# A change to a kernel

A Trainium2 kernel in raw Bass. Each change is traced through the code before it is run; then its result is given, and at the end why.

## The inputs

From the reference program:

~~~python
D_MODEL = 1024
BATCH = 1
SEQ = 256
DEPTH = 2
POOL_WINDOWS = (2, 4, 8, 16)
POOL_GROUPS = len(POOL_WINDOWS)
POOL_GROUP_DIM = D_MODEL // POOL_GROUPS
POOL_WIDTH = POOL_GROUPS * POOL_GROUP_DIM
ATTN_GROUPS = ((128, 1), (512, 4), (2048, 16))
HEADS_PER_GROUP = 4
N_HEADS = HEADS_PER_GROUP * len(ATTN_GROUPS)
HEAD_DIM = D_MODEL // 8
ATTN_WIDTH = N_HEADS * HEAD_DIM
ATTN_OUT = HEADS_PER_GROUP * HEAD_DIM
Q_BLOCK = 64
NEG_INF = -1e30
N_BUCKETS = 32
MAX_DISTANCE = 1024
D_FF = ((8 * D_MODEL // 3 + 255) // 256) * 256
CONV_WIDTH = 3
EPS = 1e-6
SPLITS = [int(s) for s in np.cumsum([POOL_WIDTH, ATTN_WIDTH, ATTN_WIDTH, ATTN_WIDTH, D_MODEL])]
IN_WIDTH = POOL_WIDTH + 3 * ATTN_WIDTH + 2 * D_MODEL
DEPTH_2 = 1
GRID_W = 64
CTX_LEN = 256
HEAD_DIM_2 = D_MODEL // 16
A_HEADS = 4
B_HEADS = 4
C_HEADS = 8
A_WIDTH = A_HEADS * HEAD_DIM_2
B_WIDTH = B_HEADS * HEAD_DIM_2
C_WIDTH = C_HEADS * HEAD_DIM_2
MIX_WIDTH = A_WIDTH + B_WIDTH + C_WIDTH
HGRN_CHUNK = 16
def setup_inputs(seed=0):
    out = dict(first_inputs(seed))
    for name, value in second_inputs(seed + 1).items():
        if name != "x":
            out[name + "_2"] = value
    return out
def setup_inputs(seed=0):
    import zlib
    import numpy as np
    out = dict(_drawn_inputs(seed))
    spreads = {}
    factors = {'pool_scale': 3.872,
     'norm1': 3.139,
     'conv_b': 17.528,
     'rel_bias': 2.947,
     'norm1_gain_2': 7.641,
     'norm2_gain_2': 36.6,
     'b_ada_2': 2.704,
     'hgrn_gn_gain_2': 64.0,
     'rwkv_w_up_2': 32.208,
     'rwkv_a0_2': 8.0,
     'rwkv_kk_scale_2': 64.0,
     'rwkv_k_a_2': 8.0,
     'rwkv_ln_gain_2': 64.0,
     'rwkv_ln_bias_2': 64.0,
     'na_q_gain_2': 64.0,
     'na_k_gain_2': 64.0,
     'na_rpb_2': 64.0,
     'b_router_group_2': 51.848,
     'b_router_expert_2': 64.0,
     'norm2': 5.626,
     'ctx_2': 3.043,
     'c_ctx_2': 4.304,
     'rwkv_w0_2': 8.0}
    for name, (base, spread) in spreads.items():
        noise = np.random.default_rng([zlib.crc32(name.encode()), seed]).standard_normal(out[name].shape)
        drawn = base * np.exp(spread * noise) if base else spread * noise
        out[name] = jnp.asarray(drawn.astype(out[name].dtype))
    for name, factor in factors.items():
        out[name] = (out[name] * factor).astype(out[name].dtype)
    return out
~~~

## The kernel

This version passes the check below. Parts that the changes do not touch are left out, as marked.

~~~python
from contextlib import ExitStack
import numpy as np
import concourse.bass as bass
from concourse import mybir
F32 = mybir.dt.float32
U32 = mybir.dt.uint32
ALU = mybir.AluOpType
ACT = mybir.ActivationFunctionType
AX_X = mybir.AxisListType.X
P = 128
D = 1024
KT = D // P
S = 256
# ... lines 14 to 17 left out
SLOTS, SLOTS_X = 4, 12
BLOCK = 4096
DMA_SCRATCH = 1024
R_SIZE = 36360
# ... lines 22 to 31 left out
FT = FF // P
# ... lines 33 to 40 left out
    jobs = [("x1", j, "dve") for j in range(4)]
# ... lines 42 to 78 left out
def first_blocks():
    blocks = []
    for l in range(DEPTH):
        ahead = {("up", 0): (8 * l, 8 * l + 1), ("up", 3): (8 * l + 2,), ("up", 4): (8 * l + 3,)}
# ... lines 83 to 138 left out
CTX = 256
T2 = S + CTX
# ... lines 141 to 149 left out
QUAD = 4
SLOTS_E = P // QUAD
TURNS = N_EXP // QUAD
TURN_BLOCKS = 3 * QUAD
CH = 64
NCH = T2 // CH
LCH = S // CH
# ... lines 157 to 245 left out
MIXER_STEPS = mixer_steps()
def group_jobs(stage, g):
# ... lines 248 to 259 stand in the diff
    if stage[0] == "M":
        return [("T1", 8 * g + n, "act"), ("XV", 8 * g + n, "act")]
    return [("XU", 8 * g + n, "dve")] if n < 5 else [("XTU", 8 * g + n, "dve")]
def by_halves(c):
    return 4 * (c % 2) + c // 2
def second_plan():
    jobs = [("vec", 0, "dve")]
# ... lines 267 to 321 left out
        at = MIXER_STEPS.index(("near", NA_PARTS * p + 1))
        behind = [job for step, g in MIXER_STEPS[:at] if step == "group" for job in group_jobs(*g)]
        order.insert(max(order.index(job) for job in behind[-1:] + [("ns", 2 * p, "dve")]) + 1, late)
    return order
# ... lines 326 to 332 stand in the diff
        order.insert(order.index(after) + 1, ("wout", j))
    bank, earlier, n = {}, {}, 0
    emptied_at = {job[:2]: at for at, job in enumerate(taken_order())}
    last, taken_at = [None] * 8, [-1] * 8
    tail = False
    for job in order:
        own = 1
        if job == ("mt", 0):
# ... lines 341 to 344 left out
            b = 3
        elif tail and ("y", 0) not in bank:
# ... lines 347 to 360 stand in the diff
    i = np.arange(P)
    blk = (i[:, None] // H2 == i[None, :] // H2).astype(np.float32)
# ... lines 363 to 415 left out
def build(nc, d, out):
    ctx = ExitStack()
    with ctx:
        def sb(name, shape, dt=F32):
            return ctx.enter_context(nc.sbuf_tensor(name, shape, dt))
        def sem(name):
            return ctx.enter_context(nc.semaphore(name))
        def rounded_views(*pieces):
            with ExitStack() as over:
                return [over.enter_context(nc.sbuf_tensor(name, shape, F32R if name[:3] != "gap" else F32))
# ... lines 426 to 428 left out
        wring = sb("wring", [P, SLOTS, BLOCK])
# ... lines 430 to 432 left out
        ident = sb("ident", [P, P])
# ... lines 434 to 451 left out
        R = sb("R", [P, R_SIZE])
        at = [0]
        def part(*shape):
            n = int(np.prod(shape))
            v = R[:, at[0]:at[0] + n]
            at[0] += n
            if len(shape) == 1:
                return v
            names = "abcd"[:len(shape)]
            return v.rearrange(f"p ({' '.join(names)}) -> p {' '.join(names)}", **dict(zip(names, shape)))
# ... lines 462 to 490 left out
        at[0] = logit_at
# ... lines 492 to 500 left out
        ps_p = ctx.enter_context(nc.psum_tensor("ps_p", [P, 1024], F32))
        ps_q = ctx.enter_context(nc.psum_tensor("ps_q", [P, 1024], F32))
        bank = [ps_p[:, 0:512], ps_p[:, 512:1024], ps_q[:, 0:512], ps_q[:, 512:1024]]
        ps_s = ctx.enter_context(nc.psum_tensor("ps_s", [P, 1024], F32))
        ps_t = ctx.enter_context(nc.psum_tensor("ps_t", [P, 1024], F32))
# ... lines 506 to 596 left out
        at[0] = 0
# ... lines 598 to 627 left out
        pB_r, pB_k, pB_v = part(2, S), part(2, T2), part(2, T2)
# ... lines 629 to 672 left out
        ring_at = [2 * BLOCK]
        def ring_part(*shape):
            n = int(np.prod(shape))
            v = wring[:, :, :].rearrange("p s n -> p (s n)")[:, ring_at[0]:ring_at[0] + n]
            ring_at[0] += n
            if len(shape) == 1:
                return v
            names = "abcd"[:len(shape)]
            return v.rearrange(f"p ({' '.join(names)}) -> p {' '.join(names)}", **dict(zip(names, shape)))
        XS, XP = ring_part(2, S), ring_part(2, S)
        Qd, Kd = ring_part(2, 2, S), ring_part(2, 2, S)
        Ksum = ring_part(2, S)
        AT, ATx = ring_part(2, ST, 2, P), ring_part(2, 2, 2, P)
        kcT, hst = ring_part(2, ST, A_W), ring_part(2, 2, P)
        assert ring_at[0] <= SLOTS * BLOCK
        IP, IS = fF[:, :, 0:S], fB[:, :, 0:S]
        ring_at[0] = 2 * BLOCK
# ... lines 690 to 707 stand in the diff
            w.G, w.W2 = w.T1, w.X
            w.ends = w.aa.rearrange("p (c t) -> p c t", t=64)
        assert ring_at[0] >= work_end
        kunit = ring_part(2, T2)
        nPT = ring_part(2, 4, P)
        kk_sq = (ring_part(T2), ring_part(T2))
        assert ring_at[0] <= SLOTS * BLOCK
        at[0] = r_area
        NN = part(4, 2, LCH, 64)
        rh = part(4, S)
# ... lines 718 to 736 stand in the diff
        at[0] = x_area
        yb, ysq, nSA, bo, gg = part(8, 64), part(8, 64), part(4, LCH, 64), part(8), part(8, 64)
        assert at[0] <= r_area
        at[0] = route_area
# ... lines 741 to 748 left out
        earlier, all_ones, sweep_from = moe_c[:, 0:P], moe_c[:, P:2 * P], moe_c[:, 2 * P:]
# ... lines 750 to 754 left out
        at[0] = turn_area
# ... lines 756 to 766 left out
        rpb_dram = nc.dram_tensor("window_bias", (C_HEADS, 7, P), F32, kind="Internal").ap()
# ... lines 768 to 770 left out
        full2, moe_full, moe_used = sem("full2"), sem("moe_full"), sem("moe_used")
        act_emptied2 = sem("act_emptied2")
# ... lines 773 to 780 left out
        dve_emptied2 = sem("dve_emptied2")
# ... lines 782 to 792 left out
        rstage_zero, fk_ready, lev_b = sem("rstage_zero"), sem("fk_ready"), sem("lev_b")
        def bank2(name, j):
# ... lines 795 to 800 stand in the diff
            who, n = EMPTIED2[job]
            eng.wait_ge(act_emptied2 if who == "act" else dve_emptied2, n)
# ... lines 803 to 843 left out
        def _(sp):
# ... lines 845 to 867 left out
            def flat(name, off, n, m):
# ... lines 869 to 871 left out
            def mod_at(part_of, c, ap):
                at_ = (part_of // 2) * P * 512 + (part_of % 2) * 2 * SLOTS_E * 512 + c * 512
# ... lines 874 to 942 left out
            for n, (l, name, j) in enumerate(BLOCKS1):
                if n >= SLOTS:
                    wait_free(n - SLOTS)
                if name == "ada":
                    src = d["w_ada_2"][0].rearrange("(p k) n -> p k n", p=P)[:, 2 * (j % 4):2 * (j % 4) + 2,
# ... lines 948 to 951 left out
                else:
                    src, k = source(l, name, j)
                size = src.shape[2] * k
                dst = wring[:, n % SLOTS, 0:size].rearrange("p (k n) -> p k n", k=k)
                if n == 0:
                    sp.dma_start(dst[:, 0:4, :], src[:, 0:4, :]).then_inc(first_in, 16)
                    dst, src = dst[:, 4:8, :], src[:, 4:8, :]
# ... lines 959 to 995 left out
            for n, (c, width) in enumerate(IN2):
# ... lines 997 to 1007 left out
                if n == 12:
# ... lines 1009 to 1013 left out
                    for q in range(2):
                        for r in range(6):
                            src = bass.AP(tensor=rpb_dram.tensor, offset=(1 - q + r) * P + 1,
# ... lines 1017 to 1027 left out
            def load_pair(sw_, pair, by_k=False):
                for odd in range(2):
                    for b in range(TURN_BLOCKS):
# ... lines 1031 to 1033 left out
                        first = pair * (2 * QUAD) + odd * QUAD
                        sp.wait_ge(moe_used, used_by(sw_, pair, m - SLOTS_X + 1))
                        if which < 2:
                            src = gates_d[which][bass.ds(first + c, 1)].rearrange("u (p k) n -> p u (k n)", p=P)
                            dst = expert_block(m).rearrange("p (u n) -> p u n", u=1)
                        elif by_k and odd and c >= 2:
                            src = gates_d[which][bass.ds(first, QUAD)].rearrange("u (p k) n -> p u k n", p=P)[:, :, c, :]
                            dst = expert_block(m).rearrange("p (u n) -> p u n", u=QUAD)
                        else:
                            src = gates_d[which][bass.ds(first + 2 * (c % 2), 2)].rearrange("u (p k) n -> p u k n", p=P)\
# ... lines 1044 to 1063 left out
        def _(pe):
# ... lines 1065 to 1096 left out
            for l in range(DEPTH):
# ... lines 1098 to 1114 left out
                def split_rows(name, j, xh, xl, tokens_out=False, low_ready=None, x_parts=None):
# ... lines 1116 to 1122 left out
                    last = k_tiles(name) - 1
# ... lines 1124 to 1228 left out
                for i in range(N_DOWN):
                    if l == DEPTH - 1 and i == 3:
                        wait_emptied(pe, l, ("up", FT - 1))
                        pe.wait_ge(vec_in, 16 * N_VEC2_DMA)
                        pe.transpose(bank2("vec", 0)[:, 0:N_VEC2], vrows[0:N_VEC2, :], ident[0:N_VEC2, 0:N_VEC2]).then_inc(full2, 1)
# ... lines 1234 to 1249 left out
            def fill(name, j):
                n = JOB2[(name, j)]
                assert n == done2[0], (name, j, JOBS2[done2[0]])
                done2[0] += 1
                return open_bank(name, j)
# ... lines 1255 to 1298 left out
            def heads64(b, chunks, lhs, rhs, start=True, stop=True, out=None, skip=False):
                for c in chunks:
                    for hd in range(2):
                        q = slice(64 * hd, 64 * hd + 64)
                        o = c if out is None else out(c)
                        mm = pe.matmul(b[q, 64 * o:64 * o + 64], lhs(q, c), rhs(q, c), start=start, stop=stop,
                                       skip_group_check=skip)
                return mm
            def to_parity(b, lhs, rhs):
                for n in range(NCH // 2):
                    for hd in range(2):
                        q = slice(64 * hd, 64 * hd + 64)
                        for par in range(2):
# ... lines 1312 to 1333 stand in the diff
            for j in range(4):
                turn4("xc", j, lambda k, t: ctxb[:, t, k * P:(k + 1) * P])
# ... lines 1336 to 1338 left out
            def level(name, j, parts):
                b = [fill(name, j + par) for par in range(2)]
                for i, (q_of, k_of, pr, ts, tq) in enumerate(parts):
                    for par in range(2):
                        q = slice(64 * par, 64 * par + 64)
                        mm = pe.matmul(b[par][:, i * P:(i + 1) * P], k_of[q, pr, ts * P:(ts + 1) * P],
                                       q_of[q, pr, tq * P:(tq + 1) * P], start=True, stop=True)
                        if i == len(parts) - 1:
                            mm.then_inc(full2, 1)
            idn = lambda q, c: ident[q, q]
# ... lines 1349 to 1354 stand in the diff
                w, x = work[pr], inputs_of(g)
                if stage == "gates":
                    q = slice(64 * dr, 64 * dr + 64)
                    b = fill("wz", g)
                    pe.matmul(b[:, :], wup[q, pr * P:(pr + 1) * P], pB_w[q, :], start=True, stop=True).then_inc(full2, 1)
                    b = fill("az", g)
# ... lines 1361 to 1377 stand in the diff
                    heads64(b, lat, ck_(x.kh), ck_(rg), out=lambda c: c + LCH).then_inc(full2, 1)
                elif stage == "G":
# ... lines 1380 to 1394 stand in the diff
                elif stage == "Psi":
                    wait_emptied2(pe, ("H", g))
# ... lines 1397 to 1403 stand in the diff
                        pe.wait_ge(inverse_begun, g + 1)
                    else:
                        wait_emptied2(pe, ("XU", 8 * g + n - 1))
# ... lines 1407 to 1413 stand in the diff
                    wait_emptied2(pe, ("XV", 8 * g + n))
                    if n < 5:
                        b = fill("XU", 8 * g + n)
                        to_parity(b, hh_(w.XT), hh_(w.T1)).then_inc(full2, 1)
                    else:
                        b = fill("XTU", 8 * g + n)
                        heads64(b, every, hh_(w.T1), hh_(w.XT), out=by_halves).then_inc(full2, 1)
# ... lines 1421 to 1447 left out
            for step, g in MIXER_STEPS:
# ... lines 1449 to 1520 left out
                elif step == "rope":
# ... lines 1522 to 1524 left out
                    src = (cq, cq, ck, ck)[g]
# ... lines 1526 to 1533 left out
                        pe.matmul(b[:, :], ones_blk, kk_sq[pr], start=True, stop=True).then_inc(full2, 1)
                elif step == "vtok":
# ... lines 1536 to 1542 stand in the diff
                    mm.then_inc(full2, 1)
                elif step == "bstart":
                    pe.wait_ge(th_ready, 1)
# ... lines 1546 to 1597 left out
            for i in range(1, 7):
# ... lines 1599 to 1612 left out
                elif i == 4:
                    wait_emptied2(pe, ("mt", 0))
# ... lines 1615 to 1766 left out
        def _(act_eng):
# ... lines 1768 to 1793 left out
            def turned(l, name, n):
                for j in range(4):
                    if (l, name, j) == (0, "x1", 2):
                        first_part(0)
                    wait_full(a, l, (name, j))
                    a.activation(half_tile(j, x_high, name == "x1"), half_bank((name, j), name == "x1"), ACT.Copy).then_inc(x_high_ready, 1)
            for l in range(DEPTH):
# ... lines 1801 to 1857 left out
                for g in range(4):
                    b = bank[JOB[("pool", g)] % 4]
                    wait_full(a, l, ("pool", g))
                    for kk in range(2):
                        k = 2 * g + kk
                        ins = a.activation(x_high[:, k, :], b[:, kk * S:(kk + 1) * S], ACT.Copy,
                                           scale=cols[:, V_PS + k:V_PS + k + 1])
# ... lines 1865 to 1894 left out
                for j in range(11):
# ... lines 1896 to 1898 left out
                    for kk in range(2):
                        f = 2 * j + kk
                        a.activation(act[:, f, :], b[:, kk * S:(kk + 1) * S], ACT.Identity,
                                     scale=cols[:, V_CW + FT + f:V_CW + FT + f + 1],
# ... lines 1903 to 1934 left out
            for j in range(4):
                t, c = j // 2, slice((j % 2) * 512, (j % 2 + 1) * 512)
# ... lines 1937 to 1940 left out
                a.wait_ge(sumsq2, 2 * j + 4)
            a.wait_ge(ms2, 2)
# ... lines 1943 to 1948 stand in the diff
                def rounded(j):
                    a.activation(hT_high[:, 2 * j:2 * j + 2, part_of], hT[:, 2 * j:2 * j + 2, part_of], ACT.Copy).then_inc(hT_ready, 1)
                for j in (0, 2):
                    b = full_bank((name, j))
                    for kk_ in range(2):
                        k = 2 * j + kk_
                        ins = a.activation(hT[:, k, part_of], b[:, kk_ * S:(kk_ + 1) * S], ACT.Identity,
                                           scale=mulT[:, c, k:k + 1], bias=mod_col(c, 0, k))
                    ins.then_inc(hT_act, 1)
                    a.wait_ge(hT_act, (first + j) // 2 + 1)
                    rounded(j)
                    a.wait_ge(hT_dve, (first + j) // 2 + 1)
# ... lines 1961 to 1968 stand in the diff
                        b = b.rearrange("p (c s) -> p c s", c=split)
                a.activation(dst, b, func, scale=scale).then_inc(act_emptied2, 1)
# ... lines 1971 to 1999 left out
            def near(i):
# ... lines 2001 to 2007 left out
                elif part_of == 4:
                    a.wait_ge(nexp_done, 2 * p + 2)
                    a.wait_ge(nsum_turned, p + 1)
                    for hd in range(2):
                        a.activation(nL[:, hd, :], nL[:, hd, :], ACT.Copy, scale=st[:, o + 4 + hd:o + 5 + hd]).then_inc(nprob_ready, 1)
# ... lines 2013 to 2017 left out
            def exponentials(g, second):
                x = inputs_of(g)
                a.wait_ge(exp_in, 2 * g + 1 + second)
                if second:
                    a.activation(x.kap, x.kap, ACT.Exp, scale=-DECAY).then_inc(exp_out, 1)
                else:
# ... lines 2024 to 2027 left out
                    a.activation(x.dend, x.cc[:, (CH - 1 if g < 2 else 0)::CH], ACT.Exp, scale=-DECAY).then_inc(exp_out, 1)
            def group_step(stage, g):
                dr, pr = g // 2, g % 2
                w = work[pr]
                if stage == "gates":
                    x = inputs_of(g)
                    for name, dst, vec in (("wz", x.sw, "rwkv_w0_2"), ("az", x.aa, "rwkv_a0_2")):
                        c = VEC2[vec][0] + g
                        b = full_bank((name, g))
                        a.activation(dst, b, ACT.Sigmoid, bias=cols2[:, c:c + 1]).then_inc(act_emptied2, 1)
                    if g == 3:
                        wait_emptied2(a, ("b", 7))
                        a.activation(pB_g, pB_g, ACT.Sigmoid).then_inc(th_ready, 1)
# ... lines 2041 to 2055 stand in the diff
                elif stage[0] == "M":
                    take(("T1", 8 * g + int(stage[-1])), w.T1[:, :, :])
                    take(("XV", 8 * g + int(stage[-1])), w.XT[:, :, :])
            for step, g in MIXER_STEPS:
# ... lines 2060 to 2069 left out
                elif step == "level" and LEVELS[g] >= COPY_FROM:
                    n = LEVELS[g]
                    for j in range(4):
                        dr, par = j // 2, j % 2
                        if dr == 0:
                            wait_emptied2(a, ("lev", 4 * (g - 1) + 2 + par))
# ... lines 2076 to 2098 left out
                elif step == "knorm":
                    a.wait_ge(kn_ready, 1)
                    a.activation(kk_sq[0], kk_sq[0], ACT.Sqrt)
# ... lines 2102 to 2108 stand in the diff
                    a.activation(pB_w, pB_w, ACT.Tanh).then_inc(th_ready, 1)
                elif step == "near":
# ... lines 2111 to 2138 left out
            for t in range(ST):
                a.activation(xs[:, t, :].rearrange("p (k q) -> p k q", k=KT), h[:, t, :].rearrange("p (q k) -> p k q", k=KT),
                             ACT.Copy, scale=st[:, 30 + t:31 + t]).then_inc(xs3_ready, 1)
# ... lines 2142 to 2146 left out
            def expert_turn(sw_, pair, odd):
                m0 = odd * TURN_BLOCKS
                a.wait_ge(moe_full, turn(sw_, pair, odd, 1, 8))
                for i in range(4):
                    ins = a.activation(xg[:, i, :], banks8[0][:, i * P:(i + 1) * P], ACT.Identity,
                                       scale=mulT[:, 2, i:i + 1], bias=mod2[:, 0, i:i + 1])
# ... lines 2153 to 2166 left out
        def _(v):
# ... lines 2168 to 2183 left out
            def second_vectors():
                wait_full2(v, ("vec", 0))
                v.tensor_copy(cols2, bank2("vec", 0)[:, 0:N_VEC2]).then_inc(dve_emptied2, 1)
# ... lines 2187 to 2250 left out
            def turned(l, name, n):
                for j in range(4):
                    if (l, name, j) == (0, "x1", 2):
                        first_part(0)
                    v.wait_ge(x_high_ready, 4 * (2 * l + n) + j + 1)
                    v.tensor_tensor(half_tile(j, x_low, name == "x1"), half_bank((name, j), name == "x1"),
                                    half_tile(j, x_high, name == "x1").bitcast(F32), ALU.subtract).then_inc(x_low_ready, 1)
                    if j:
                        v.wait_ge(x_low_ready, 4 * (2 * l + n) + j)
                        v.nop().then_inc(dve_emptied, 1)
                v.wait_ge(x_low_ready, 4 * (2 * l + n) + 4)
                v.nop().then_inc(dve_emptied, 1)
# ... lines 2263 to 2447 left out
            def x2_evac(name, c, first):
# ... lines 2449 to 2456 left out
                for j in range(4):
                    v.wait_ge(hT_ready, first + j + 1)
                    v.tensor_tensor(hT_low[:, 2 * j:2 * j + 2, part_of], hT[:, 2 * j:2 * j + 2, part_of],
                                    hT_high[:, 2 * j:2 * j + 2, part_of].bitcast(F32), ALU.subtract).then_inc(dve_emptied2, 1)
# ... lines 2461 to 2474 left out
            def shift(j):
# ... lines 2476 to 2488 left out
                ins.then_inc(dve_emptied2, 1)
            def level_f(n):
# ... lines 2491 to 2496 left out
                if n <= len(LEVELS):
# ... lines 2498 to 2500 left out
                    for r in range(2):
                        shape = [P, S // (2 * bw), bw]
# ... lines 2503 to 2507 left out
            def near_logits(p, hd):
# ... lines 2509 to 2517 left out
                v.tensor_scalar(L[:, S:T2], b[:, S:T2], H2 ** -0.5, None, ALU.mult).then_inc(dve_emptied2, 1)
# ... lines 2519 to 2521 left out
            def near(i):
# ... lines 2523 to 2525 left out
                if part_of == 1 and p:
                    b = full_bank(("no", p - 1))
                    t = (p - 1) % 2
                    v.tensor_copy(mixT[:, 4 + (p - 1) // 2, t * P:(t + 1) * P], b[:, 0:P]).then_inc(dve_emptied2, 1)
# ... lines 2530 to 2535 left out
            def merge(n, dr):
                return rw_merge[:, 6 * dr + n:6 * dr + n + 1, :].broadcast_to([P, NCH, 64])
            def merge4(n, dr):
                return rw_merge[:, 6 * dr + n:6 * dr + n + 1, :].unsqueeze(1).broadcast_to([P, 2, NCH // 2, 64])
            def mask4(m, dr):
                return rw_mask[:, 2 * dr + m:2 * dr + m + 1, :].unsqueeze(1).broadcast_to([P, 2, NCH // 2, 64])
            def b3(job):
# ... lines 2543 to 2551 stand in the diff
                if piece == 0:
                    wait_emptied2(v, ("az", g))
                    rm = reset[:, dr, :]
                    if dr == 0:
                        v.tensor_tensor_scan(x.cc, rm, x.sw, 0.0, ALU.mult, ALU.add).then_inc(exp_in, 1)
                    else:
                        v.tensor_tensor_scan(x.cc[:, ::-1], rm[:, ::-1], x.sw[:, ::-1], 0.0, ALU.mult, ALU.add)\
                            .then_inc(exp_in, 1)
                    v.wait_ge(exp_in, 2 * g + 1)
                elif piece == 1:
                    v.tensor_tensor(x.kap, x.cc, x.sw, ALU.subtract).then_inc(exp_in, 1)
# ... lines 2563 to 2566 left out
                elif piece == 3:
                    if dr == 0:
                        chain(v.tensor_copy(ksum[:, pr, :], x.tmp1[:, 0:S]))
                    else:
                        chain(v.tensor_tensor(ksum[:, pr, :], ksum[:, pr, :], x.tmp1[:, 0:S], ALU.add))
                    chain(v.tensor_tensor(x.kh, x.tmp1, x.alp, ALU.mult))
                    chain(v.tensor_tensor(x.alp, x.aa, x.alp, ALU.mult))
                elif piece == 4:
                    chain(v.tensor_tensor(rh[:, g, :], pB_r[:, pr, :], x.tmp2[:, 0:S], ALU.mult))
# ... lines 2576 to 2582 stand in the diff
                w = work[pr]
# ... lines 2584 to 2602 stand in the diff
                if step == "proj" and g[0] == "b":
                    shift(g[1])
                elif step == "split":
                    low_in2(g)
                elif step == "carry_in":
# ... lines 2608 to 2619 left out
                    v.tensor_tensor(Kd[:, 0, :, :], kF[:, :, S:T2], XS[:, :, :], ALU.mult).then_inc(kc_ready, 1)
                    v.tensor_tensor(Kd[:, 1, :, :], kB[:, :, S:T2], XP[:, :, :], ALU.mult).then_inc(kc_ready, 1)
# ... lines 2622 to 2626 left out
                elif step == "carry":
                    wait_full2(v, ("kcT", 1))
                    level_f(0)
                    for j in range(2):
                        b = full_bank(("hs", j))
                        v.tensor_tensor(hst[:, j, :, :], b[:, 0:A_W].rearrange("p (r m) -> p r m", r=2),
                                        ones_blk.unsqueeze(1).broadcast_to([P, 2, P]), ALU.mult).then_inc(dve_emptied2, 1)
                elif step == "diag":
                    for par in range(2):
                        b = full_bank(("diag", par))
                        v.tensor_copy(at3[par], b.rearrange("p (h s) -> p h s", h=4)).then_inc(dve_emptied2, 1)
                    wait_emptied2(v, ("diag", 1))
                elif step == "level":
                    level_f(g + 1)
                    for j in range(4 if LEVELS[g] < COPY_FROM else 0):
                        dr, par = j // 2, j % 2
# ... lines 2643 to 2645 left out
                        v.copy_predicated(at3[par], hg_mask[:, 2 * g + dr:2 * g + dr + 1, :].broadcast_to([P, 4, P]),
                                          b.rearrange("p (h s) -> p h s", h=4)).then_inc(dve_emptied2, 1)
# ... lines 2648 to 2660 left out
                elif step == "qsum":
                    for j, dst in enumerate((nst[0:8, 0, :], nst[0:8, 1:3, :].rearrange("p a s -> p (a s)"))):
                        b = full_bank(("qs", j))
                        v.tensor_scalar(dst, b[0:8, 0:S * (j + 1)], 1.0 / 64, EPS, ALU.mult, ALU.add).then_inc(dve_emptied2, 1)
# ... lines 2665 to 2673 left out
                elif step == "qnorm":
                    for j in (2 * g, 2 * g + 1):
                        x = cq[:, 2 * j:2 * j + 2, :].rearrange("p a s -> p (a s)") if j < 2 else ck[:, j - 2, :]
                        v.scalar_tensor_tensor(x, x, col("na_q_gain_2" if j < 2 else "na_k_gain_2", 0), full_bank(("qn", j)),
                                               ALU.mult, ALU.mult).then_inc(dve_emptied2, 1)
# ... lines 2679 to 2991 left out
~~~

## The check

Each version is built for the chip and then run in the instruction-level simulator with its race detector on. The run must end, and the outputs must be finite and agree with the reference within bounds. A version can fail by a data race, a semaphore race, a deadlock, NaN or inf, wrong values, a read of memory that it has not written, or a refusal by the build. The simulator fills memory that was never written with NaN and refuses most reads of bytes that still belong to an earlier tile.

## Change 1, to the kernel above

~~~diff
--- before.py
+++ after.py
@@ -248,12 +248,12 @@
     if stage == "gates":
         return [("wz", g, "act"), ("az", g, "act")]
     if stage == "products":
-        return [("LT", g, "act"), ("L1", g, "act"), ("tk", g, "act"), ("ta", g, "act"), ("tkk", g, "act"),
-                ("M2T", g, "dve"), ("NN", g, "dve")]
+        return [("LT", g, "act"), ("L1", g, "act"), ("ta", g, "act"), ("M2T", g, "dve"), ("tk", g, "act"), ("tkk", g, "act"),
+                ("NN", g, "dve")]
     if stage == "G":
-        return [("W2", g, "act"), ("G", g, "act")]
+        return [("W2", g, "act")]
     if stage == "H":
-        return [("HN", g, "act"), ("H", g, "act"), ("PH", g, "dve")]
+        return [("G", g, "act"), ("H", g, "act"), ("HN", g, "act"), ("PH", g, "dve")]
     if stage == "Psi":
         return [("PS", g, "act"), ("GT", g, "act")]
     n = int(stage[-1])
@@ -326,7 +326,9 @@
 for _name, _j, _e in taken_order():
     _count[_e] += 1
     EMPTIED2[(_name, _j)] = (_e, _count[_e])
-QUADS = ("vt", "ta", "tkk", "LT", "L1", "M2T", "T1", "XV", "XU", "W2", "G", "H", "PH", "PS")
+QUADS = ("ta", "tkk", "LT", "L1", "M2T", "T1", "XU", "W2", "G", "H", "PH", "PS")
+BESIDE = {"LT": "ta", "M2T": "tkk", "G": "H"}
+PLACE = {"LT": 0, "ta": 1, "M2T": 0, "tkk": 1, "H": 0, "G": 1}
 def second_banks():
     order = [job[:2] for job in EMPTIED_ORDER if job[0] != "wout"]
     for j, after in enumerate((("st", 4), ("st", 5), ("st", 6), ("y", 0))):
@@ -347,14 +349,19 @@
             b, n = n % 3, n + 1
         elif tail:
             b, n = n % 4, n + 1
+        elif job[0] in BESIDE.values():
+            lead = next((name, job[1]) for name, other in BESIDE.items() if other == job[0])
+            bank[job], earlier[job] = bank[lead], []
+            continue
         elif job[0] in QUADS:
             own, b = 2, min(range(0, 8, 2), key=lambda i: max(taken_at[i], taken_at[i + 1]))
         else:
             b = min(range(8), key=lambda i: taken_at[i])
         bank[job] = b
-        earlier[job] = [last[i] for i in range(b, b + own) if last[i]]
+        earlier[job] = [before for i in range(b, b + own) for before in last[i] or ()]
+        jobs = (job, (BESIDE[job[0]], job[1])) if job[0] in BESIDE else (job,)
         for i in range(b, b + own):
-            last[i], taken_at[i] = job, emptied_at[job]
+            last[i], taken_at[i] = jobs, max(emptied_at[x] for x in jobs)
     return bank, earlier
 BANK2, EARLIER2 = second_banks()
 def second_constants():
@@ -690,18 +697,29 @@
         nsq, nrot = ring_part(4, T2), ring_part(4, S)
         ring_at[0] = 3 * BLOCK
         nst = ring_part(3, S)
+        ring_flat = wring[:, :, :].rearrange("p s n -> p (s n)")
+        R_flat = R[:, :]
+        def side_by_side(flat, first, second):
+            apart = second - first
+            start = min(first, flat.shape[1] - 2 * apart)
+            return lambda q, o: flat[q, start:start + 2 * apart].rearrange("p (a x) -> p a x", a=2)\
+                [:, :, first - start + o:first - start + o + 64]
         work_end = ring_at[0]
         work = [Area(), Area()]
         for i, w in enumerate(work):
             ring_at[0] = 2 * i * BLOCK
-            w.sw, w.aa, w.cc, w.tmp1, w.tmp2 = ring_part(T2), ring_part(T2), ring_part(T2), ring_part(T2), ring_part(T2)
-            w.kap, w.alp, w.kh = ring_part(T2), ring_part(T2), ring_part(T2)
+            w.sw, w.kap, w.cc, w.tmp1, w.tmp2 = ring_part(T2), ring_part(T2), ring_part(T2), ring_part(T2), ring_part(T2)
+            w.aa, w.alp, w.kh = ring_part(T2), ring_part(T2), ring_part(T2)
+            w.kap_ends = side_by_side(ring_flat, 2 * i * BLOCK + T2, 2 * i * BLOCK + 5 * T2)
             w.dend = st[:, 40 + 8 * i:48 + 8 * i]
         ring_at[0] = BLOCK
         for w in work:
-            w.LT, w.alpt, w.kht, w.mt = ring_part(NCH, 64), ring_part(NCH, 64), ring_part(NCH, 64), ring_part(T2)
+            w.LT, w.alpt, w.kht = ring_part(NCH, 64), ring_part(NCH, 64), ring_part(NCH, 64)
+            w.mt_at = ring_at[0]
+            w.mt = ring_part(T2)
         ring_at[0] = 3 * BLOCK
         for w in work:
+            w.W2_kapt = side_by_side(ring_flat, w.mt_at, ring_at[0])
             w.kapt = ring_part(NCH, 64)
             w.X, w.XT, w.T1, w.M2T, w.Hfull = (x.rearrange("p (c t) -> p c t", t=64)
                                                for x in (w.mt, w.cc, w.tmp2, w.sw, w.tmp1))
@@ -718,19 +736,25 @@
         ksum = part(2, S)
         GT = part(4, LCH, 64)
         vtk = part(2, NCH, 64)
-        PhiT, Psi = part(4, NCH, 64), part(4, NCH, 64)
+        PhiT = part(4, NCH, 64)
+        Psi_at = at[0]
+        Psi = part(4, NCH, 64)
         states = part(NCH, 4, 64)
         assert at[0] <= n_area
         at[0] = R_SIZE - BLOCK
         ahead = [Area(), Area()]
         w = ahead[0]
-        w.sw, w.aa, w.cc, w.tmp1, w.kap, w.kh, w.alp = part(T2), part(T2), part(T2), part(T2), part(T2), part(T2), part(T2)
+        w.sw, w.kap, w.cc, w.tmp1, w.aa, w.kh, w.alp = part(T2), part(T2), part(T2), part(T2), part(T2), part(T2), part(T2)
+        w.kap_ends = side_by_side(R_flat, R_SIZE - BLOCK + T2, R_SIZE - BLOCK + 4 * T2)
         w.tmp2, w.dend = part(S), st[:, 32:40]
         w = ahead[1]
         w.tmp2, w.dend = part(S), st[:, 0:8]
         assert at[0] <= R_SIZE
         w.sw, w.aa, w.cc, w.tmp1 = (states[:, 2 * i:2 * i + 2, :, :].rearrange("p a g t -> p (a g t)") for i in range(4))
         w.kap, w.kh, w.alp = (x.rearrange("p c t -> p (c t)") for x in (Psi[:, 2, :, :], Psi[:, 3, :, :], PhiT[:, 2, :, :]))
+        w.kap_ends = side_by_side(R_flat, Psi_at + 2 * T2, Psi_at + 4 * T2 + T2)
+        for w in ahead:
+            w.ends = w.aa.rearrange("p (c t) -> p c t", t=64)
         def inputs_of(g):
             return (work if g < 2 else ahead)[g % 2]
         y_add = pB_w.rearrange("p (c t) -> p c t", t=64)
@@ -795,6 +819,11 @@
             return banks8[BANK2[(name, j)]]
         def pair2(name, j):
             return (ps_p, ps_q, ps_s, ps_t)[BANK2[(name, j)] // 2].rearrange("p (b n) -> p b n", b=2)[:, :, 0:256]
+        def both2(name, j):
+            b = (ps_p, ps_q, ps_s, ps_t)[BANK2[(name, j)] // 2]
+            return b[:, :].rearrange("p (b n w t) -> p b n w t", b=2, n=NCH // 2, w=2)
+        def place2(name, j):
+            return both2(name, j)[:, :, :, PLACE[name], :]
         def wait_full2(eng, job):
             eng.wait_ge(full2, JOB2[job] + 1)
         def wait_emptied2(eng, job):
@@ -1312,22 +1341,26 @@
                             mm = pe.matmul(b[64 * par:64 * par + 64, hd, 64 * n:64 * n + 64], lhs(q, 2 * n + par), rhs(q, 2 * n + par),
                                            start=True, stop=True)
                 return mm
+            def two_to_parity(b, lhs, rhs, at_):
+                for n in range(NCH // 2):
+                    for hd in range(2):
+                        q = slice(64 * hd, 64 * hd + 64)
+                        for par in range(2):
+                            mm = pe.matmul(b[64 * par:64 * par + 64, hd, n, :, :], lhs(q, 2 * n + par), rhs(q, 64 * at_(2 * n + par)),
+                                           start=True, stop=True)
+                return mm
+            def turned(b, src, n_pairs):
+                for n in range(n_pairs):
+                    mm = pe.transpose(b[:, n * P:(n + 1) * P], src(n), ident[:, :])
+                return mm
             def to_heads(b, *terms):
                 for n in range(NCH // 2):
                     for i, (lhs, rhs) in enumerate(terms):
                         for par in range(2):
                             q = slice(64 * par, 64 * par + 64)
                             for hd in range(2):
-                                mm = pe.matmul(b[64 * hd:64 * hd + 64, par, 64 * n:64 * n + 64], lhs[q, 4 * hd + n, :], rhs[q, 4 * hd + n, :],
+                                mm = pe.matmul(b[64 * hd:64 * hd + 64, par, 64 * n:64 * n + 64], lhs[q, 2 * n + hd, :], rhs[q, 2 * n + hd, :],
                                                start=i == 0, stop=i == len(terms) - 1)
-                return mm
-            def turned_to_heads(b, src):
-                for n in range(NCH // 2):
-                    for par in range(2):
-                        q = slice(64 * par, 64 * par + 64)
-                        for hd in range(2):
-                            mm = pe.matmul(b[64 * hd:64 * hd + 64, par, 64 * n:64 * n + 64], src[q, 4 * hd + n, :], ident[q, q],
-                                           start=True, stop=True)
                 return mm
             wait_emptied(pe, DEPTH - 1, ("down", 3))
             pe.wait_ge(ctx_ready, 2)
@@ -1349,6 +1382,7 @@
             ck_ = lambda v: lambda q, c: v[q, 64 * c:64 * c + 64]
             cc_ = lambda v: lambda q, c: v[q, c, :]
             hh_ = lambda v: lambda q, c: v[q, by_halves(c), :]
+            by_pair = lambda v, n: v[:, 2 * n:2 * n + 2, :].rearrange("p h t -> p (h t)")
             every, lat = range(NCH), range(LCH)
             def group_step(stage, g):
                 dr, pr = g // 2, g % 2
@@ -1361,17 +1395,18 @@
                     pe.matmul(b[:, :], aup[q, pr * P:(pr + 1) * P], pB_a[q, :], start=True, stop=True).then_inc(full2, 1)
                 elif stage == "products":
                     pe.wait_ge(group_ready, g + 1)
-                    b = fill("LT", g)
-                    to_parity(b, ck_(x.alp), ck_(x.kap)).then_inc(full2, 1)
+                    fill("LT", g)
+                    two_to_parity(both2("LT", g), ck_(x.alp), x.kap_ends, lambda c: c).then_inc(full2, 1)
                     b = fill("L1", g)
-                    to_parity(b, ck_(x.kap), ck_(x.alp)).then_inc(full2, 1)
+                    mm = to_parity(b, ck_(x.kap), ck_(x.alp))
+                    fill("ta", g)
+                    mm.then_inc(full2, 2)
+                    fill("M2T", g)
+                    two_to_parity(both2("M2T", g), ck_(x.kh), x.kap_ends, lambda c: c).then_inc(full2, 1)
                     b = fill("tk", g)
-                    heads64(b, every, ck_(x.kap), idn, out=by_halves).then_inc(full2, 1)
-                    for name, src in (("ta", x.alp), ("tkk", x.kh)):
-                        b = fill(name, g)
-                        to_parity(b, ck_(src), cc_(w.ends)).then_inc(full2, 1)
-                    b = fill("M2T", g)
-                    to_parity(b, ck_(x.kh), ck_(x.kap)).then_inc(full2, 1)
+                    mm = heads64(b, every, ck_(x.kap), idn, out=by_halves)
+                    fill("tkk", g)
+                    mm.then_inc(full2, 2)
                     b = fill("NN", g)
                     rg = rh[:, g, :]
                     heads64(b, lat, ck_(x.alp), ck_(rg))
@@ -1380,15 +1415,15 @@
                     wait_emptied2(pe, ("M2T", g))
                     b = fill("W2", g)
                     to_heads(b, (w.M2T, vtk[:, pr, :, :])).then_inc(full2, 1)
-                    wait_emptied2(pe, ("XTU", 8 * g + 5))
-                    b = fill("G", g)
-                    to_parity(b, hh_(w.XT), hh_(w.kapt)).then_inc(full2, 1)
                 elif stage == "H":
                     wait_emptied2(pe, ("W2", g))
+                    wait_emptied2(pe, ("XTU", 8 * g + 5))
+                    fill("G", g)
+                    mm = two_to_parity(both2("G", g), hh_(w.XT), w.W2_kapt, by_halves)
+                    fill("H", g)
+                    mm.then_inc(full2, 2)
                     b = fill("HN", g)
                     heads64(b, lat, hh_(w.XT), hh_(w.W2)).then_inc(full2, 1)
-                    b = fill("H", g)
-                    to_parity(b, hh_(w.XT), hh_(w.W2)).then_inc(full2, 1)
                     wait_emptied2(pe, ("G", g))
                     b = fill("PH", g)
                     to_heads(b, (w.G, w.alpt)).then_inc(full2, 1)
@@ -1397,7 +1432,7 @@
                     b = fill("PS", g)
                     to_heads(b, (w.kht, vtk[:, pr, :, :]), (w.alpt, w.Hfull)).then_inc(full2, 1)
                     b = fill("GT", g)
-                    heads64(b, lat, hh_(w.kapt), hh_(w.XT)).then_inc(full2, 1)
+                    turned(b, lambda n: by_pair(w.G, n), LCH // 2).then_inc(full2, 1)
                 elif stage[0] == "M":
                     n = int(stage[-1])
                     if n == 1:
@@ -1407,7 +1442,7 @@
                     b = fill("T1", 8 * g + n)
                     to_heads(b, (w.LT, w.X)).then_inc(full2, 1)
                     b = fill("XV", 8 * g + n)
-                    turned_to_heads(b, w.X).then_inc(full2, 1)
+                    turned(b, lambda m: by_pair(w.X, m), NCH // 2).then_inc(full2, 1)
                 else:
                     n = int(stage[-1])
                     wait_emptied2(pe, ("T1", 8 * g + n))
@@ -1536,7 +1571,7 @@
                     wait_emptied2(pe, ("b", 6))
                     for pr in range(2):
                         b = fill("vt", pr)
-                        to_parity(b, lambda q, c: pB_v[q, pr, 64 * c:64 * c + 64], idn).then_inc(full2, 1)
+                        turned(b, lambda n: pB_v[:, pr, n * P:(n + 1) * P], NCH // 2).then_inc(full2, 1)
                     b = fill("vh", 0)
                     for pr in range(2):
                         mm = heads64(b, lat, lambda q, c: pB_v[q, pr, 64 * c:64 * c + 64], idn, out=lambda c: LCH * pr + c)
@@ -1943,6 +1978,8 @@
             a.activation(st[:, 20:24], st[:, 16:20], ACT.Sqrt).then_inc(rms2, 1)
             def full_bank(job):
                 wait_full2(a, job)
+                if job[0] in PLACE:
+                    return place2(*job)
                 return pair2(*job) if job[0] in QUADS else bank2(*job)
             def x2_evac(name, c, first):
                 part_of = slice(0, S) if c == 0 else slice(S, T2)
@@ -1961,8 +1998,15 @@
                     rounded(j + 1)
             def take(job, dst, func=ACT.Copy, scale=1.0, n=512, split=None):
                 b = full_bank(job)
-                if job[0] in QUADS:
+                if job[0] in PLACE:
+                    dst = dst.rearrange("p (n b) t -> p b n t", b=2)
+                elif job[0] == "L1":
+                    dst, b = dst.rearrange("p (n b) t -> p b n t", b=2), b.rearrange("p b (n t) -> p b n t", t=64)
+                elif job[0] in QUADS:
                     dst = dst.rearrange("p (b n) t -> p b (n t)", b=2)
+                elif job[0] == "XV":
+                    dst = dst.rearrange("p (b n) t -> p n b t", b=2)
+                    b = b.rearrange("p (n b t) -> p n b t", n=NCH // 2, b=2)
                 else:
                     b = b[:, 0:n]
                     if split:
@@ -2041,15 +2085,16 @@
                 elif stage == "products":
                     take(("LT", g), w.LT[:, :, :], scale=-1.0)
                     take(("L1", g), w.X[:, :, :], scale=-1.0)
+                    take(("ta", g), w.alpt[:, :, :])
                     take(("tk", g), w.kapt[:, :, :], split=NCH)
-                    take(("ta", g), w.alpt[:, :, :])
+                    wait_emptied2(a, ("M2T", g))
                     take(("tkk", g), w.kht[:, :, :])
                 elif stage == "G":
-                    take(("W2", g), w.W2[:, :, :], split=NCH)
-                    take(("G", g), w.G[:, :, :], split=NCH)
+                    take(("W2", g), w.W2[:, :, :])
                 elif stage == "H":
+                    take(("G", g), w.G[:, :, :])
+                    take(("H", g), w.Hfull[:, :, :], scale=-1.0)
                     take(("HN", g), Hn[:, g, :, :], n=S, scale=-1.0, split=LCH)
-                    take(("H", g), w.Hfull[:, :, :], scale=-1.0)
                 elif stage == "Psi":
                     take(("PS", g), Psi[:, g, :, :], split=NCH)
                     take(("GT", g), GT[:, g, :, :], n=S, split=LCH)
@@ -2102,7 +2147,7 @@
                     a.activation(kk_sq[1], kk_sq[1], ACT.Sqrt).then_inc(kroot_ready, 1)
                 elif step == "vtok":
                     for pr in range(2):
-                        take(("vt", pr), vtk[:, pr, :, :])
+                        take(("vt", pr), vtk[:, pr, :, :], split=NCH)
                     take(("vh", 0), vtkh.rearrange("p r c t -> p (r c t)"))
                 elif step == "tanh":
                     wait_emptied2(a, ("b", 3))
@@ -2543,9 +2588,13 @@
                 return full_bank(job).rearrange("p (c t) -> p c t", t=64)
             def b4(job):
                 wait_full2(v, job)
+                if job[0] in PLACE:
+                    return place2(*job)
                 return pair2(*job).rearrange("p b (n t) -> p b n t", t=64)
             def h4(x):
                 return x.rearrange("p (b n) t -> p b n t", b=2)
+            def n4(x):
+                return x.rearrange("p (n b) t -> p b n t", b=2)
             idb = id64.unsqueeze(1).broadcast_to([P, NCH, 64])
             def prepare(g, piece):
                 dr, pr, x = g // 2, g % 2, inputs_of(g)
@@ -2576,7 +2625,7 @@
                     v.wait_ge(exp_out, 2 * g + 2)
                     chain(v.tensor_tensor(x.kap, x.kap, kunit[:, pr, :], ALU.mult))
                 else:
-                    v.tensor_tensor(work[pr].ends, idb, x.dend.unsqueeze(2).broadcast_to([P, NCH, 64]), ALU.mult)\
+                    v.tensor_tensor(x.ends, idb, x.dend.unsqueeze(2).broadcast_to([P, NCH, 64]), ALU.mult)\
                         .then_inc(group_ready, 1)
             def group_step(stage, g):
                 dr, pr = g // 2, g % 2
@@ -2584,19 +2633,19 @@
                 if stage == "products":
                     wait_emptied2(v, ("L1", g))
                     v.copy_predicated(w.X[:, :, :], merge(0, 1 - dr), idb).then_inc(inverse_begun, 1)
-                    v.tensor_tensor(h4(w.M2T), b4(("M2T", g)), mask4(0, dr), ALU.mult).then_inc(dve_emptied2, 1)
+                    v.tensor_tensor(n4(w.M2T), b4(("M2T", g)), mask4(0, dr), ALU.mult).then_inc(dve_emptied2, 1)
                     if g == 0:
                         v.wait_ge(nbias_ready, 1)
                     v.tensor_tensor(NN[:, g, :, :, :].rearrange("p a c t -> p (a c) t"), b3(("NN", g)), mask(1, dr), ALU.mult)\
                         .then_inc(dve_emptied2, 1)
                 elif stage == "H":
-                    v.tensor_tensor(h4(PhiT[:, g, :, :]), w.ends.rearrange("p (n b) t -> p b n t", b=2), b4(("PH", g)), ALU.subtract)\
+                    v.tensor_tensor(h4(PhiT[:, g, :, :]), inputs_of(g).ends.rearrange("p (n b) t -> p b n t", b=2), b4(("PH", g)), ALU.subtract)\
                         .then_inc(dve_emptied2, 1)
                     wait_emptied2(v, ("PH", g))
                 elif stage[0] == "X":
                     n = int(stage[-1])
                     if n < 5:
-                        v.copy_predicated(h4(w.X), merge4(n, 1 - dr), b4(("XU", 8 * g + n))).then_inc(dve_emptied2, 1)
+                        v.copy_predicated(n4(w.X), merge4(n, 1 - dr), b4(("XU", 8 * g + n))).then_inc(dve_emptied2, 1)
                     else:
                         v.copy_predicated(w.XT[:, :, :], merge(n, dr), b3(("XTU", 8 * g + n))).then_inc(dve_emptied2, 1)
             for step, g in MIXER_STEPS:
~~~

### Trace

1. The diff, hunk by hunk.
 - `group_jobs`: products becomes LT, L1, ta, M2T, tk, tkk, NN. G moves from stage G to H, whose order is G, H, HN, PH.
 - `QUADS`, `BESIDE`, `PLACE`, `second_banks`: vt and XV become one-bank jobs; LT/ta, M2T/tkk and G/H share a bank pair; `last` holds tuples.
 - `side_by_side`: two-run views of wring or R. In `work` and `ahead[0]` aa and kap change places; each `ahead` gets its own `ends`.
 - `both2`, `place2`: PSUM pair views.
 - PE: `two_to_parity`, `turned`, new slot order in `to_heads`, `then_inc(full2, 2)`.
 - ACT: new layouts in `take`, new order, one wait on M2T.
 - DVE: `n4`, `place2`, `x.ends`.

2. Do the paired SBUF views hit the right columns? T2 = 512, BLOCK = 4096, wring is 16384 wide.
 - work[0]: sw 0, kap 512, cc 1024, tmp1 1536, tmp2 2048, aa 2560, alp 3072, kh 3584, end 4096. The view takes 512 and 2560, apart 2048. For work[1] it takes 8704 and 10752, with start min(8704, 12288) = 8704. Both pairs are kap and aa, and `w.ends` is `w.aa`.
 - `W2_kapt`, group 0: mt_at = 4096 + 1536 = 5632, kapt at 12288, apart 6656, start = min(5632, 16384 − 13312 = 3072) = 3072. The inner offset 2560 gives 5632 and 12288. For pr = 1: 7680 and 12800, apart 5120, start 6144, offset 1536, correct again. The largest o + 64 is 512, inside the row.
 - ahead[0]: T2 and 4·T2 past R_SIZE − BLOCK, kap and aa in the new order; start R_SIZE − 3584 is below R_SIZE − 3072.
 - ahead[1]: kap is `Psi[:, 2]`, at Psi_at + 1024. aa is `states[:, 2:4]`, at Psi_at + 2048 + 512. The expression `Psi_at + 4 * T2 + T2` agrees.
 The steps stay in one partition row, and partitions come from dim 0, as the Trainium skill's SBUF page requires.

3. Are the paired matmuls legal in PSUM? The output is `b[64*par:64*par+64, hd, n, :, :]`, 128 contiguous fp32 columns; n = 0..3 fills 512, one bank. Row tile hd goes to bank hd, so two row tiles never share a bank in these loops. Each matmul has start and stop set, so cleared bits hurt no accumulation. Contents: LT gives alpᵀkap at w = 0 and alpᵀends at w = 1, matching PLACE LT 0, ta 1. M2T/tkk match likewise. G's matmul gives XTᵀW2 at 0 (H) and XTᵀkapt at 1 (G), again matching.

4. Do the slot orders agree between writers and readers? `to_heads` now reads slot 2n+hd.
 - LT, ta, tkk, G, H go through `(n b) t -> b n t` with b the bank hd: slot 2n+hd. L1 does the same, and M2T and XU use `n4`.
 - vtk: the transpose of `pB_v[:, pr, n*P:(n+1)*P]` puts (par, t) on partitions and (hd, dim) in columns n·128 + hd·64, so slot 2n+hd. `split=NCH` copies it straight.
 - XV: `by_pair(X, n)` is [(par,t), (hd,u)]; turned it is [(hd,u), (par,t)]. The take stores it at (b n) with b = par, slot 4·par+n, which is `by_halves(2n+par)`. XU and XTU read `hh_(XT)`.
 - T1 and W2 leave `to_heads` with banks by par, and the default QUADS path gives 4·par+n. kapt comes from `out=by_halves`.
 - GT was kaptᵀXT, the transpose of G = XTᵀkapt. Turning slots 2n, 2n+1 of G gives columns n·128 + par·64 = 64c for c = 0..3, natural order, 256 columns, as `n=S, split=LCH` takes.
 - PhiT: ends as `(n b)` with b = par minus PH's pair by par, both [P,2,4,64].
 Nothing stays in the old order among the printed readers.

5. Does the full2 count stay right? With LT at index k: LT +1 gives k+1; L1's last matmul +2 gives k+3, so L1 waits k+2 and ta k+3; M2T gives k+4; tk +2 gives k+6 for tk and tkk; NN k+7. The fill order equals the job order, so the assertion in `fill` holds. ta's data comes from LT's earlier matmuls, and the TensorE page states that matmuls complete in program order. H: G and H by +2, HN, PH, also equal.
 Is +2 legal? The skill overview says compute semaphores increment by 1, and every printed compute increment before was 1. It states no refusal of 2, and `then_inc` takes a count. This remains open as a small build risk.

6. Bank reuse and PSUM collisions. `lead` precedes its partner in every list, so `bank[lead]` exists. The partner's `earlier` is empty, because the leader waited for both banks. `last` names both jobs, and `taken_at` takes the later one, so the next user waits for M2T (DVE) and tkk (ACT).
 Can DVE and ACT read M2T's pair together? ACT has `wait_emptied2(a, ("M2T", g))` before tkk; LT/ta and G/H are both read by ACT alone. That closes the collision.
 Does the wait make a cycle? DVE's M2T needs L1 emptied, which ACT does before tk. PE sends M2T before tk, and its own product waits do not name tkk. No cycle in the printed lines.

7. ACT counts: takes LT, L1, ta, tk, tkk follow the ACT entries of the list; G, H, HN likewise. `taken_order` itself is left out.

8. Read-after-write in stage H. PE waits W2, then XTU 5, then reads XT, W2 and kapt; tk was taken earlier on ACT, so W2's count covers it. PH waits for G emptied; Psi waits for H, later on ACT than G, tkk and ta.
 Can `w.G`, which is T1, be overwritten before GT reads it? The next T1 write comes in M of g+2, after products of g+2, which overwrite the alpt that PS of g still needs; so Psi of g must come earlier already.

9. Lifetime of `ends` in `ahead`: it must now last until PH of g = 2 and 3. In ahead[1] it lies in `states`. The states' writers are left out; they need PhiT and Psi, which for g = 3 come after PH. In ahead[0] the printed lines show no other user of that part of R before the MoE areas.
 aa is last read as aa in piece 3, on DVE, under `chain`, before the `x.ends` write.

10. Moved gate output: aa of work[1] goes from 8704 to 10752, over Kd (10240..11264) and the second half of nrot (same columns if its 2·BLOCK base holds). ACT writes it at gates of g = 1, earlier than kap was written there. Kd serves as a matmul operand; reads by PE issued before wz are covered by the full2 wait. For nrot, ACT passes `a.wait_ge(kn_ready, 1)` in knorm; whether that follows the reads of nrot and precedes gates lies in left-out lines.

11. Weighing. Layouts, counts and bank orders close on printed lines. The riskiest new access is the pair shared by M2T and tkk, closed by `wait_emptied2(a, ("M2T", g))`. Left over are aa's move over nrot (a possible race) and the increment by 2 (a possible refusal), neither shown to fail. The forecast is a pass.

Verdict before the run: it passes the check (chance of passing: 72 in 100).

### Result

The version passed the check.

## Why change 1 passed

A near version failed with a data race:

~~~text
PsumBankConflict: PSUM bank conflict (core 0): DVE READ(ps_p) and the earlier Activation READ(ps_p) both use PSUM bank 0, partitions 0-31, and nothing orders them: the earlier instruction is Activation instruction #537 and engine DVE is only synchronized with Activation instructions through #535.
Prior Instruction I-13612 : ACT Activation wait:S[full2]>=96 out=[dt.float32@wring_set+5120:[[16384, 128], [64, 2], [128, 4], [1, 64]]] in=[dt.float32@ps_p_set+64:[[1024, 128], [128, 8], [1, 64]], 0, 1, 0] func=ActivationFunctionType.Copy  update:S[act_emptied2]++1
[cut]
~~~

From that version to this one:

~~~diff
--- before.py
+++ after.py
@@ -249,5 +249,5 @@
         return [("wz", g, "act"), ("az", g, "act")]
     if stage == "products":
-        return [("LT", g, "act"), ("L1", g, "act"), ("ta", g, "act"), ("M2T", g, "dve"), ("tkk", g, "act"), ("tk", g, "act"),
+        return [("LT", g, "act"), ("L1", g, "act"), ("ta", g, "act"), ("M2T", g, "dve"), ("tk", g, "act"), ("tkk", g, "act"),
                 ("NN", g, "dve")]
     if stage == "G":
@@ -1403,9 +1403,9 @@
                     mm.then_inc(full2, 2)
                     fill("M2T", g)
-                    mm = two_to_parity(both2("M2T", g), ck_(x.kh), x.kap_ends, lambda c: c)
+                    two_to_parity(both2("M2T", g), ck_(x.kh), x.kap_ends, lambda c: c).then_inc(full2, 1)
+                    b = fill("tk", g)
+                    mm = heads64(b, every, ck_(x.kap), idn, out=by_halves)
                     fill("tkk", g)
                     mm.then_inc(full2, 2)
-                    b = fill("tk", g)
-                    heads64(b, every, ck_(x.kap), idn, out=by_halves).then_inc(full2, 1)
                     b = fill("NN", g)
                     rg = rh[:, g, :]
@@ -2087,6 +2087,7 @@
                     take(("L1", g), w.X[:, :, :], scale=-1.0)
                     take(("ta", g), w.alpt[:, :, :])
+                    take(("tk", g), w.kapt[:, :, :], split=NCH)
+                    wait_emptied2(a, ("M2T", g))
                     take(("tkk", g), w.kht[:, :, :])
-                    take(("tk", g), w.kapt[:, :, :], split=NCH)
                 elif stage == "G":
                     take(("W2", g), w.W2[:, :, :])
~~~

The place most likely to break is the PSUM pair that `BESIDE` gives to both M2T and tkk. DVE reads the M2T half with `b4(("M2T", g))`, and ACT reads the tkk half. The halves are disjoint columns, but they lie in the same banks and partitions, and the PSUM page of the Trainium skill says that two engines on one bank and quadrant collide, reads against reads included. Separate columns therefore protect nothing; an order is needed.

The line that gives it is `wait_emptied2(a, ("M2T", g))` before `take(("tkk", g), w.kht[:, :, :])`. ACT cannot start the tkk read before DVE's M2T read has raised its count. Placing tk first gives ACT other work meanwhile.

The near version took tkk straight after ta, without that wait. Its message shows an ACT Copy reading `ps_p` from offset 64, the `PLACE` 1 half, and a DVE read of `ps_p` that nothing orders with it, both in bank 0. The printed destination, `wring` at 5120, is `w.kht` of `work[0]` (4096 plus 512 each for LT and alpt), so the ACT read is the tkk take. `BESIDE` puts M2T in the same pair, where DVE reads it. The numbers agree: in the near order L1, ta, tkk, if tkk is #537 then L1 is #535, the take that DVE waits for with `wait_emptied2(v, ("L1", g))` before its M2T read. The reordering of fills and of `then_inc(full2, 2)` keeps the counts in step with the new job order.

On a chip. No chip run of this version is shown, and a pass in the simulator leaves that open.

The trace in hindsight. Step 6 decided it: it asked whether DVE and ACT can read M2T's pair together and closed that with the wait that the near version lacked. Recounted, step 2's offsets (512 and 2560, 5632 and 12288, 10752) and step 5's full2 values hold, as does the slot order in step 4. The pass settles, for this build and simulator, the doubt over `then_inc(full2, 2)` in step 5, and shows no race reported for aa over nrot (step 10) or for `ends` inside `states` (step 9). Steps 7, 9 and 10 rested in part on left-out lines, and step 8's argument about `w.G` inferred the order of stages from data needs, since the printed lines leave `mixer_steps` out.

To carry over. When a change packs two PSUM results into one bank and different engines empty them, look for a wait that orders the two reads; disjoint columns do not separate them.
